# A change to a kernel

A Trainium2 kernel in raw Bass for eight cores. Each change is traced through the code before it is run; then its result is given, and at the end why.

## The inputs

From the reference program:

~~~python
D_MODEL = 1024
BATCH = 4
SEQ = 4096
DEPTH = 1
HEAD_DIM = 64
HEADS_PER_GROUP = 8
DILATION_GROUPS = ((128, 1), (512, 4), (2048, 16))
N_GROUPS = len(DILATION_GROUPS)
ATTN_QKV_WIDTH = N_GROUPS * HEADS_PER_GROUP * HEAD_DIM
ATTN_OUT_WIDTH = HEADS_PER_GROUP * HEAD_DIM
BAND_BLOCK = 128
ROPE_THETA = 10000.0
LRU_WIDTH = 1024
LRU_BLOCKS = 16
LRU_BLOCK_WIDTH = LRU_WIDTH // LRU_BLOCKS
CONV_WIDTH = 4
LRU_C = 8.0
N_BRANCHES = 2
SPLIT_SIZES = (ATTN_QKV_WIDTH, ATTN_QKV_WIDTH, ATTN_QKV_WIDTH, ATTN_OUT_WIDTH,
               LRU_WIDTH, LRU_WIDTH, N_BRANCHES * D_MODEL)
IN_WIDTH = sum(SPLIT_SIZES)
SPLIT_POINTS = [int(v) for v in np.cumsum(SPLIT_SIZES)[:-1]]
DEEPNORM_ALPHA = (2.0 * DEPTH) ** 0.25
DEEPNORM_BETA = (8.0 * DEPTH) ** -0.25
LN_EPS = 1e-5
NEG_INF = -1e30
def setup_inputs(seed: int = 0) -> dict:
    key = jax.random.key(seed)
    ks = jax.random.split(key, 16)
    L, D = DEPTH, D_MODEL
    x = jax.random.normal(ks[0], (BATCH, SEQ, D), jnp.float32)
    w_in = jax.random.normal(ks[1], (L, D, IN_WIDTH), jnp.float32) * D ** -0.5
    v_lo, v_hi = 2 * ATTN_QKV_WIDTH, 3 * ATTN_QKV_WIDTH
    col_scale = jnp.ones((IN_WIDTH,), jnp.float32).at[v_lo:v_hi].set(DEEPNORM_BETA)
    w_in = w_in * col_scale
    b_in = 0.02 * jax.random.normal(ks[2], (L, IN_WIDTH), jnp.float32)
    conv_w = jax.random.normal(ks[3], (L, CONV_WIDTH, LRU_WIDTH), jnp.float32) * CONV_WIDTH ** -0.5
    conv_b = 0.02 * jax.random.normal(ks[4], (L, LRU_WIDTH), jnp.float32)
    lru_wr = jax.random.normal(ks[5], (L, LRU_BLOCKS, LRU_BLOCK_WIDTH, LRU_BLOCK_WIDTH), jnp.float32) * LRU_BLOCK_WIDTH ** -0.5
    lru_br = 0.02 * jax.random.normal(ks[6], (L, LRU_WIDTH), jnp.float32)
    lru_wi = jax.random.normal(ks[7], (L, LRU_BLOCKS, LRU_BLOCK_WIDTH, LRU_BLOCK_WIDTH), jnp.float32) * LRU_BLOCK_WIDTH ** -0.5
    lru_bi = 0.02 * jax.random.normal(ks[8], (L, LRU_WIDTH), jnp.float32)
    a_c = jax.random.uniform(ks[9], (L, LRU_WIDTH), jnp.float32, 0.9, 0.999)
    a0 = a_c ** (1.0 / LRU_C)
    lru_lambda = jnp.log(a0) - jnp.log1p(-a0)
    w_attn_proj = jax.random.normal(ks[10], (L, ATTN_OUT_WIDTH, D), jnp.float32) * ATTN_OUT_WIDTH ** -0.5 * DEEPNORM_BETA
    w_lru_proj = jax.random.normal(ks[11], (L, LRU_WIDTH, D), jnp.float32) * LRU_WIDTH ** -0.5 * DEEPNORM_BETA
    w_out = jax.random.normal(ks[12], (L, D, D), jnp.float32) * D ** -0.5 * DEEPNORM_BETA
    b_out = 0.02 * jax.random.normal(ks[13], (L, D), jnp.float32)
    ln_gain = 1.0 + 0.02 * jax.random.normal(ks[14], (L, D), jnp.float32)
    ln_bias = 0.02 * jax.random.normal(ks[15], (L, D), jnp.float32)
    return {"x": x, "w_in": w_in, "b_in": b_in, "conv_w": conv_w, "conv_b": conv_b,
            "lru_wr": lru_wr, "lru_br": lru_br, "lru_wi": lru_wi, "lru_bi": lru_bi,
            "lru_lambda": lru_lambda, "w_attn_proj": w_attn_proj, "w_lru_proj": w_lru_proj,
            "w_out": w_out, "b_out": b_out, "ln_gain": ln_gain, "ln_bias": ln_bias}
~~~

## The kernel

This version passes the check below. Parts that the changes do not touch are left out, as marked.

~~~python
import contextlib
import numpy as np
import concourse.bass as bass
import concourse.mybir as mybir
from concourse.bass_utils import run_bass_kernel_spmd
F32 = mybir.dt.float32
BF16 = mybir.dt.bfloat16
AF = mybir.ActivationFunctionType
ALU = mybir.AluOpType
NT = 2048
ALPHA = 2.0 ** 0.25
LN_EPS = 1e-5
DILS = (1, 4, 16)
C_BIN, C_CW, C_CB, C_BR, C_BI, C_LAM, C_FLAG, C_ONE, C_MHALF, C_MONE, NCST = 0, 72, 104, 112, 120, 128, 136, 137, 138, 139, 140
D_HBIN, D_HBR, D_HBI, D_HSC, D_SC1, D_FBU, D_TMP, NCST2 = 0, 72, 80, 88, 96, 104, 112, 128
B_ID, B_PM, B_ONES, B_MASK, NCB = 0, 128, 256, 320, 1344
GROUP_HALO = {1: 128, 4: 512, 16: 2048}
def unit_slots(u):
    p, g = u // 3, u % 3
    d = DILS[g]
    out = []
    for j in range(4):
        if g == 0:
            out.append(("s", u, 36 + p, 4 + j, 0, 512))
        out += [("k", u, 12 + 4 * g + p, 4 + j, 0, 512), ("q", u, 4 * g + p, 4 + j, 0, 512)]
    if d == 16:
        out += [("k", u, 12 + 4 * g + p, j, 0, 512) for j in range(4)]
    else:
        out.append(("k", u, 12 + 4 * g + p, 3, 512 - GROUP_HALO[d], GROUP_HALO[d]))
    out += [("v", u, 24 + 4 * g + p, 4 * b, 4) for b in range(d // 4)] if d > 1 else [("v", u, 24 + p, 0, 1)]
    out += [("v", u, 24 + 4 * g + p, d + 4 * b, 4) for b in range(4)]
    return out
def schedule():
    ev = []
    at = 0
    for u in range(12):
        slots = unit_slots(u)
        n = len(slots)
        for i, slot in enumerate(slots):
            ev.append((float(at + i), slot))
            if u:
                ev += [(at + i + 0.1, ("step", u - 1, k)) for k in range(9) if k * n // 9 == i]
        at += n
    ev += [(at + 2.0 * k, ("step", 11, k)) for k in range(9)]
    first, pitch = 18.2, (at - 16.0) / 32
    for t in range(32):
        b = first + pitch * t
        if t % 4 == 0:
            ev.append((b - 0.1, ("dg", t // 4)))
        ev += [(b, ("u", t)), (b + 3, ("c", t)), (b + 5.5, ("r", t)), (b + 5.5, ("i", t)), (b + 6.5, ("e", t)), (b + 6.5, ("ic", t))]
        if t % 4 == 3:
            ev.append((b + 7.5, ("sq", t // 4)))
            ev += [(b + 9.0 + 1.5 * j, ("h", t - 3 + j)) for j in range(4)]
    base = at + 3.0
    for s in range(42):
        b = base + 4 * s
        mid = []
        if 0 <= s - 1 < 32:
            mid.append(("c", 32 + s - 1))
        if s < 32:
            mid.append(("u", 32 + s))
        if 0 <= s - 7 < 32:
            mid.append(("g", 32 + s - 7))
        if 0 <= s - 2 < 32:
            mid += [("r", 32 + s - 2), ("i", 32 + s - 2), ("e", 32 + s - 2)]
        if s % 4 == 0 and s < 32:
            mid.append(("dg", 8 + s // 4))
        if 0 <= s - 6 < 32:
            mid += [("z", 32 + s - 6), ("h", 32 + s - 6)]
        if 0 <= s - 2 < 32:
            mid.append(("ic", 32 + s - 2))
            if (s - 2) % 4 == 3:
                mid.append(("sq", 8 + (s - 2) // 4))
        if 4 <= s < 8:
            mid.append(("fin", s - 4))
        ev += [(b + 0.2 * i, m) for i, m in enumerate(mid)]
    return [e for _, e in sorted(ev, key=lambda pe: pe[0])]
EV = schedule()
PEKINDS = "skqvucriz"
SLOTS = [e for e in EV if e[0] in PEKINDS]
LAST_STEP = EV.index(("step", 11, 8))
N_PJ3 = sum(e[0] in PEKINDS for e in EV[:LAST_STEP])
AT = {e[:2]: n for n, e in enumerate(SLOTS) if e[0] in "ucriz"}
def chunk_of(e):
    if e[0] in "skqv":
        return e[2], 0
    if e[0] in "uz":
        return (40 if e[0] == "u" else 48) + (e[1] // 4) % 8, e[1] // 32
    return None
LOADS, BUF = [], {}
_first, _last = {}, {}
for _n, _e in enumerate(SLOTS):
    _key = ("bd", _e[1] // 4) if _e[0] in "ri" else chunk_of(_e)
    if _key is not None:
        _first.setdefault(_key, _n)
        _last[_key] = _n
_rings = ([], [], [])
for _key in sorted(_first, key=lambda key: _first[key]):
    _r = 2 if _key[0] == "bd" else 1 if 40 <= _key[0] < 48 and _key[1] == 0 else 0
    _size, _i = (4, 1, 2)[_r], len(_rings[_r])
    _done = _last[_rings[_r][_i - _size]] if _i >= _size else -1
    BUF[_key] = ((0, 4, 6)[_r] + _i % _size, _i // _size + 1)
    LOADS.append((_first[_key], BUF[_key][0], _key, _done))
    _rings[_r].append(_key)
PIECES, PIECE, PLAST = [], [], []
for _e in SLOTS:
    if _e[0] in "kq":
        if not PIECES or PIECES[-1] != _e[3:6]:
            PIECES.append(_e[3:6])
            PLAST.append(0)
        PIECE.append(len(PIECES) - 1)
        PLAST[-1] = len(PIECE)
UPIECE = [min(p for p, e in zip(PIECE, [e for e in SLOTS if e[0] in "kq"]) if e[1] == u) for u in range(12)]
def build():
    nc = bass.Bass("TRN2", target_bir_lowering=False)
    dt = lambda name, shape, kind="ExternalInput": nc.dram_tensor(name, shape, F32, kind=kind).ap()
    xT_d = dt("xT", [8, 128, 4096])
    xres_d = dt("xres", [16, 128, 1024])
    win_d = dt("win", [72, 128, 1024])
    cst_d = dt("cst", [128, NCST])
    cb_d = dt("cb", [128, NCB])
    vb_d = dt("vb", [12, 128, 128])
    tab_d = dt("tab", [8, 128, 1024])
    bd_d = dt("bd", [8, 128, 256])
    wap_d = dt("wap", [4, 128, 1024])
    wlp_d = dt("wlp", [8, 128, 1024])
    wo_d = dt("wo", [8, 128, 1024])
    bc_d = dt("bc", [3, 128, 1024])
    y_d = dt("y", [16, 128, 1024], kind="ExternalOutput")
    with contextlib.ExitStack() as st:
        sem = lambda name: st.enter_context(nc.semaphore(name))
        sb = lambda name, shape, dtp: st.enter_context(nc.sbuf_tensor("s_" + name, shape, dtp))
        ps = lambda name, shape, dtp: st.enter_context(nc.psum_tensor(name, shape, dtp))
        XT = sb("XT", [128, 8 * 4096], BF16)
        XTv = XT[:].rearrange("p (k t) -> p k t", k=8)
        AG = sb("AG", [128, 4 * NT], BF16)
        AGv = AG[:].rearrange("p (k t) -> p k t", k=4)
        cst = sb("cst", [128, NCST], F32)
        cst2 = sb("cst2", [128, NCST2], F32)
        CB = sb("CB", [128, NCB], BF16)
        NW = 6
        wbfs = sb("wbf", [128, NW * 1024], BF16)
        wbf = [wbfs[:, 1024 * i:1024 * i + 1024] for i in range(NW)]
        ARENA_F = 28688
        arena = sb("arena", [128, ARENA_F], F32)
        pA = [ps("pA%d" % i, [128, 512], F32) for i in range(2)]
        pB = ps("pB", [128, 512], F32)
        pSS = ps("pSS", [128, 1024], F32)
        pS = [pSS[:, 512 * i:512 * i + 512] for i in range(2)]
        pX = ps("pX", [128, 512], F32)
        pY = ps("pY", [128, 512], F32)
        pT = ps("pT", [128, 1024], BF16)
        pT32 = pT[:].bitcast(F32)
        XY = [pX[:, 0:512], pY[:, 0:512]]
        PJ = [pA[0][:, 0:512], pA[1][:, 0:512], pT32, pB[:, 0:512]]
        P8 = PJ + [pS[0], pS[1], pX[:, 0:512], pY[:, 0:512]]
        BANK = [n % 4 if n < N_PJ3 else (n - N_PJ3) % 8 for n in range(len(SLOTS))]
        BEFORE = [max([m for m in range(max(0, n - 12), n) if BANK[m] == BANK[n]], default=-1) for n in range(len(SLOTS))]
        class Carver:
            def __init__(self, off=0):
                self.off = off
            def f32(self, n):
                a = arena[:, self.off:self.off + n]
                self.off += n
                assert self.off <= ARENA_F, self.off
                return a
            def bf16(self, n):
                return self.f32(n // 2).bitcast(BF16)
# ... lines 169 to 171 left out
        ones64 = CB[:, B_ONES:B_ONES + 64]
        mask = lambda at: CB[:, B_MASK + at:B_MASK + at + 512]
        xcols = lambda kc, lo, cols: XTv[:, kc, lo:lo + cols]
        cv = Carver()
        ACC = cv.f32(4096)
        ACCv = ACC.rearrange("p (a t) -> p a t", a=2)
        NTB = 3
        TB = [cv.f32(1024) for _ in range(NTB)]
# ... lines 180 to 182 left out
        NKS = 2
# ... lines 184 to 186 left out
        sgt = cv.f32(512)
        vb = cv.f32(128)
        KM = [cv.bf16(2048) for _ in range(2)]
        KH = [cv.bf16(GROUP_HALO[d]) for d in DILS]
        QT = [cv.bf16(2048) for _ in range(2)]
        VM = [cv.bf16(2048) for _ in range(2)]
        VH = [cv.bf16(128 * d) for d in DILS]
        PP = [cv.bf16(1024) for _ in range(2)]
        def v_tile(u, tile):
            d = DILS[u % 3]
            return VH[u % 3][:, 128 * tile:128 * tile + 128] if tile < d else VM[u % 2][:, 128 * (tile - d):128 * (tile - d) + 128]
        def by_residue(ap, d, s, m0, m1):
            return ap[:, m0:m1] if d == 1 else ap.rearrange("p (m r) -> p r m", r=d)[:, s, m0:m1]
        def x_keys(kc, d, tile):
            if tile < d:
                s, t0 = tile, 2048 - 128 * d
            else:
                s, blk = (tile - d) // (16 // d), (tile - d) % (16 // d)
                t0 = 2048 + 128 * d * blk
            return by_residue(XTv[:, kc, :], d, s, t0 // d, t0 // d + 128)
        def acc_view(d, c):
            if d == 1:
                return ACCv[:, :, 256 * c:256 * c + 256]
            if d == 4:
                return ACCv.rearrange("p a (m r) -> p a r m", r=4)[:, :, c // 2, 256 * (c % 2):256 * (c % 2) + 256]
            return ACCv.rearrange("p a (m r) -> p a r m", r=16)[:, :, 2 * c:2 * c + 2, :]
        def xy_view(bank, d):
            return bank.rearrange("p (a r m) -> p a r m", a=2, r=2) if d == 16 else bank.rearrange("p (a t) -> p a t", a=2)
        cv = Carver(20480)
        UO = 8
# ... lines 217 to 219 left out
        DG = cv.bf16(4 * 128)
        BD = [cv.bf16(256) for _ in range(2)]
# ... lines 222 to 225 left out
        HG = cv.bf16(8 * NT)
# ... lines 227 to 233 left out
        WG = lambda i: XTv[:, i // 2, 1024 * (i % 2):1024 * (i % 2) + 1024]
        cv = Carver()
        WAP = cv.bf16(4096)
        WLP = [cv.bf16(4096), set0[0].bitcast(BF16)]
        WO = [set0[1].bitcast(BF16), set0[2].bitcast(BF16)]
# ... lines 239 to 248 left out
        YA, YB, OUT = [pX, pS[0]], [pY, pS[1]], [(pB[:, 0:512], pT32)]
        TAIL = [(pB[:, 0:512], pT32), (pA[0][:, 0:512], pA[1][:, 0:512]), (pX[:, 0:512], pY[:, 0:512]), (pS[0][:, 0:512], pS[1][:, 0:512])]
# ... lines 251 to 258 left out
        XORDER = (4, 5, 6, 7, 3, 2, 1, 0)
        d_cst = sem("d_cst")
        d_tab = [sem("d_tab%d" % i) for i in range(NTB)]
        d_vb = sem("d_vb")
        s_const = sem("s_const")
        s_lam = sem("s_lam")
        s_pj = sem("s_pj")
        s_ev = sem("s_ev")
        s_vk = sem("s_vk")
        s_sgz = sem("s_sgz")
        s_sg = sem("s_sg")
# ... lines 270 to 283 left out
        s_dg = sem("s_dg")
        s_c = sem("s_c")
        s_th = sem("s_th")
        s_ti = sem("s_ti")
        s_A = sem("s_A")
        s_M = sem("s_M")
        s_sq = sem("s_sq")
        s_ic = sem("s_ic")
        s_mm = sem("s_mm")
        s_h = sem("s_h")
        s_hi = sem("s_hi")
        s_zt = sem("s_zt")
        s_zz = sem("s_zz")
        s_hg = sem("s_hg")
        s_gA = sem("s_gA")
        s_gB = sem("s_gB")
        s_thA = sem("s_thA")
        s_thB = sem("s_thB")
        s_ya = sem("s_ya")
        s_yb = sem("s_yb")
        s_m1 = sem("s_m1")
        s_m2 = sem("s_m2")
        s_mg = sem("s_mg")
        d_bc = [sem("d_bc%d" % i) for i in range(3)]
        d_row = [sem("d_row%d" % i) for i in range(4)]
        d_y = [sem("d_y%d" % i) for i in range(4)]
        s_xb = sem("s_xb")
        s_o = sem("s_o")
        s_ysum = sem("s_ysum")
        s_bn = sem("s_bn")
        s_ag = sem("s_ag")
        s_ve = sem("s_ve")
        s_rs = sem("s_rs")
        s_yg = sem("s_yg")
        s_yo = sem("s_yo")
        NCONST = 5
        N_PJ = len(SLOTS)
        N_ROPE = len(PIECE)
        N_V = sum(e[0] == "v" for e in SLOTS)
        ROPES = [sum(e[0] in "kq" and e[1] <= u for e in SLOTS) for u in range(12)]
        VS = [sum(e[0] == "v" and e[1] <= u for e in SLOTS) for u in range(12)]
        HALO_DONE = 1 + max(n for n, e in enumerate(SLOTS) if e == ("u", 31) or (e[0] == "v" and e[3] < DILS[e[1] % 3]))
        pj = lambda kind, t: AT[kind, t] + 1
        MRG_END = [(s_thA, 32), (s_thB, 32), (s_m1, 32), (s_m2, 32)]
        def u_by_act(t):
            return t < 32 or t % 2 == 1
        def done_u(t):
            if t < 32:
                return s_ua, t + 1
            return (s_ua, 32 + (t - 31) // 2) if t % 2 else (s_u, (t - 30) // 2)
        def done_c(t):
            return (s_ca, t + 1) if t < 32 else (s_c, t - 31)
        def set_before(t):
            if t < 32:
                return t - 4
            return -1 if 36 <= t < 40 else t - 4 if t < 36 else t - 8
        def done_acc(step):
            u, c = step // 8, step % 8
            if u % 3 == 0:
                return s_acc0, 8 * (u // 3) + c + 1
            return s_acc, 16 * (u // 3) + 8 * (u % 3 - 1) + c + 1
        def sp_program(sp):
            sp.dma_start(out=cst[:], in_=cst_d[:, :]).then_inc(d_cst, 16)
            def piece(p):
                tile, lo, cols = PIECES[p]
                if p >= NTB:
                    sp.wait_ge(s_rope, PLAST[p - NTB])
                both = lambda ap: ap.rearrange("p (a c) -> p a c", a=2)[:, :, lo:lo + cols]
                sp.dma_start(out=both(TB[p % NTB]), in_=both(tab_d[tile])).then_inc(d_tab[p % NTB], 16)
            def pieces(lo, hi):
                for p in range(lo, hi):
                    if p < NTB:
                        sp.wait_ge(d_x[4 + p], 16)
                    piece(p)
                    if p - 3 in UPIECE:
                        u = UPIECE.index(p - 3)
                        if u:
                            sp.wait_ge(s_vk, VS[u - 1])
                        sp.dma_start(out=vb, in_=vb_d[u]).then_inc(d_vb, 16)
            pieces(0, 2)
            done, ev, i = 2, 0, 0
            for e in SLOTS:
                ev += e[0] in "skq"
                if e[0] not in ("k", "q"):
                    continue
                cols = e[5]
                sp.wait_ge(s_ev, ev)
                if i >= NKS:
                    sp.wait_ge(s_t2, i - NKS + 1)
                for b in range(2):
                    sp.dma_start(out=ks[i % NKS][b:128:2, 0:cols], in_=kn[i % NKN][1 - b:128:2, 0:cols]).then_inc(d_sw[i % NKS], 16)
                upto = done
                while upto < len(PIECES) and (upto < NTB or PLAST[upto - NTB] <= i - 1):
                    upto += 1
                pieces(done, upto)
                done = upto
                i += 1
            sp.wait_ge(s_hg, 32)
            sp.wait_ge(s_zz, 32)
            sp.wait_ge(s_h, 64)
            sp.wait_ge(s_ic, 64)
            sp.wait_ge(s_pj, N_PJ)
            for tt in range(4):
                sp.dma_start(out=row[tt], in_=xres_d[tt]).then_inc(d_row[tt], 16)
            for i in range(3):
                sp.dma_start(out=bcb[i], in_=bc_d[i]).then_inc(d_bc[i], 16)
            for tt in range(16):
                sp.wait_ge(s_yo, tt + 1)
                sp.dma_start(out=y_d[tt], in_=row[tt % 4]).then_inc(d_y[tt % 4], 16)
                if tt + 4 < 16:
                    sp.wait_ge(d_y[tt % 4], 16 * (tt // 4 + 1))
                    sp.dma_start(out=row[tt % 4], in_=xres_d[tt + 4]).then_inc(d_row[tt % 4], 16)
            for i in range(4):
                sp.wait_ge(d_y[i], 16 * 4)
        def pe_program(pe):
            xt_ready = set()
            def wait_x(lo, hi):
                for j in range(lo // 512, (hi - 1) // 512 + 1):
                    if j not in xt_ready:
                        xt_ready.add(j)
                        pe.wait_ge(d_x[j], 16)
            def mm8(dst, w, mov):
                for kc in range(8):
                    ins = pe.matmul(dst, lhsT=w[:, 128 * kc:128 * kc + 128], rhs=mov(kc), start=(kc == 0), stop=(kc == 7))
                return ins
            n = ev = vs = 0
            known = set()
            freed = []
            def blocks(u, c):
                d = DILS[u % 3]
                nb = 16 // d
                out = []
                for gb in (2 * c, 2 * c + 1):
                    s, b = gb // nb, gb % nb
                    out.append((s, 128 * b, s if b == 0 else d + gb - 1, d + gb))
                return d, out
            def scores(u, c):
                d, ((s0, m0, p0, c0), (s1, m1, p1, c1)) = blocks(u, c)
                step = 8 * u + c
                first = p0 < d
                def kcol(hh, s, m):
                    keys = by_residue(KH[u % 3], d, s, 0, 128) if m < 0 else by_residue(KM[u % 2], d, s, m, m + 128)
                    return keys[64 * hh:64 * hh + 64]
                qcol = lambda hh, s, m, cnt: by_residue(QT[u % 2], d, s, m, m + cnt)[64 * hh:64 * hh + 64]
                if step:
                    pe.wait_ge(s_ex, step)
                else:
                    pe.wait_ge(d_cb, 16)
                for hh in range(2):
                    pe.matmul(pS[hh], lhsT=ident, rhs=mask((0 if d == 16 else 256) if first else 512), start=True, stop=False)
                pe.wait_ge(s_rope, ROPES[u])
                for hh in range(2):
                    pe.matmul(pS[hh][:, 0:128], lhsT=kcol(hh, s0, m0 - 128), rhs=qcol(hh, s0, m0, 128), start=False, stop=False)
# ... lines 437 to 447 left out
            def weighted(u, c):
                d, ((s0, m0, p0, c0), (s1, m1, p1, c1)) = blocks(u, c)
                step = 8 * u + c
                bank, P2 = XY[step % 2], PP[step % 2]
                pe.wait_ge(s_vk, VS[u])
                pe.wait_ge(s_ex, step + 1)
                if step >= 2:
                    pe.wait_ge(*done_acc(step - 2))
                if s0 == s1:
                    parts = ((p0, 0, 128, 0), (c0, 128, 384, 0), (c1, 384, 512, 128))
                else:
                    parts = ((p0, 0, 128, 0), (c0, 128, 256, 0), (p1, 256, 384, 128), (c1, 384, 512, 128))
                for summed in range(2):
                    for i, (tile, lo, hi, at) in enumerate(parts):
                        for hh in range(2):
                            lhs = ones64 if summed else v_tile(u, tile)[:, 64 * hh:64 * hh + 64]
                            to = 256 * summed + at
                            ins = pe.matmul(bank[64 * hh:64 * hh + 64, to:to + hi - lo], lhsT=lhs, rhs=P2[:, 512 * hh + lo:512 * hh + hi],
                                            start=(summed == 0 and i == 0), stop=(summed == 1 and i == len(parts) - 1),
                                            skip_group_check=True)
                ins.then_inc(s_pv, 1)
            def take_bank(n):
                if BEFORE[n] >= 0:
                    pe.wait_ge(*freed[BEFORE[n]])
                if n >= N_PJ3:
                    if BANK[n] in (4, 5):
                        pe.wait_ge(s_ex, 96)
                    if BANK[n] >= 6:
                        pe.wait_ge(*done_acc(88 + BANK[n]))
                return P8[BANK[n]]
            for e in EV:
                kind = e[0]
                if kind == "step":
                    if e[2]:
                        weighted(e[1], e[2] - 1)
                    if e[2] < 8:
                        scores(e[1], e[2])
                if kind not in PEKINDS:
                    continue
                key = chunk_of(e)
                if key is not None:
                    w = wbf[BUF[key][0]]
                    if key not in known:
                        known.add(key)
                        pe.wait_ge(d_w[BUF[key][0]], 16 * BUF[key][1])
                bank = take_bank(n)
                if kind == "v":
# ... lines 495 to 507 left out
                    vs += 1
                    freed.append((s_vk, vs))
                elif kind in "skq":
                    lo, cols = 512 * e[3] + e[4], e[5]
                    wait_x(lo, lo + cols)
                    mm8(bank[:, 0:cols], w, lambda kc: xcols(kc, lo, cols)).then_inc(s_pj, 1)
                    ev += 1
                    freed.append((s_ev, ev))
                elif kind == "u":
                    t = e[1]
                    lo = 512 * (t % 4) + 2048 * (t // 32)
                    wait_x(lo, lo + 512)
                    mm8(bank, w, lambda kc: xcols(kc, lo, 512)).then_inc(s_pj, 1)
                    freed.append(done_u(t))
                elif kind == "z":
                    t = e[1]
                    lo = 2048 + 512 * (t % 4)
                    mm8(bank, w, lambda kc: xcols(kc, lo, 512)).then_inc(s_pj, 1)
                    freed.append((s_zz, t - 31))
                elif kind == "c":
                    t = e[1]
# ... lines 529 to 537 left out
                    ins.then_inc(s_pj, 1)
                    freed.append(done_c(t))
                else:
                    t = e[1]
                    b, use = BUF["bd", t // 4]
                    pe.wait_ge(d_bd[b - 6], 16 * use)
                    pe.wait_ge(*done_c(t))
                    at = 0 if kind == "r" else 128
                    pe.matmul(bank, lhsT=BD[b - 6][:, at:at + 128], rhs=Ct[t % 2][:], start=True, stop=True).then_inc(s_pj, 1)
                    freed.append((s_th, t + 1) if kind == "r" else (s_ti, t + 1))
                n += 1
            def output(tt, banks, freed):
                for hf in range(2):
                    pe.wait_ge(s_mg, 8 * (tt // 4) + 8)
                    if tt == 0:
                        pe.wait_ge(d_wo, 16 * 8)
                    if freed:
                        pe.wait_ge(s_ysum, freed)
                    for kc in range(8):
                        ins = pe.matmul(banks[hf], lhsT=MGv[(tt // 4) % 2][:, kc, 128 * (tt % 4):128 * (tt % 4) + 128],
                                        rhs=WO[kc // 4][:, 1024 * (kc % 4) + 512 * hf:1024 * (kc % 4) + 512 * hf + 512],
                                        start=(kc == 0), stop=(kc == 7))
                    ins.then_inc(s_o, 1)
# ... lines 561 to 567 left out
            for j in range(4):
                sl = slice(512 * j, 512 * j + 512)
                for dc in range(8):
# ... lines 571 to 598 left out
                    t += 1
                    if j and dc % 2 == 1:
                        tt = 4 * (j - 1) + dc // 2
                        output(tt, OUT[0], 2 * tt)
# ... lines 603 to 606 left out
        def act_program(act):
# ... lines 608 to 614 left out
            def acc_first(u, c):
                step = 8 * u + c
                act.wait_ge(s_pv, step + 1)
                if u >= 3:
                    act.wait_ge(s_fin, 12 * (u // 3 - 1) + 3 * (c // 2) + 3)
                act.activation(out=acc_view(1, c), in_=xy_view(XY[step % 2], 1), func=AF.Identity).then_inc(s_acc0, 1)
            def exps(u, c):
                step = 8 * u + c
                act.wait_ge(s_S, step + 1)
                if step >= 2:
                    act.wait_ge(s_pv, step - 1)
                act.activation(out=PP[step % 2], in_=pSS[:, 0:1024], func=AF.Exp, scale=0.125).then_inc(s_ex, 1)
            for e in EV:
                kind = e[0]
                if kind in PEKINDS:
                    src = P8[BANK[n]]
                    n += 1
                if kind == "step":
                    u, k = e[1], e[2]
                    if k and u % 3 == 0:
                        acc_first(u, k - 1)
                    if k < 8:
                        exps(u, k)
                elif kind == "s":
# ... lines 639 to 643 left out
                    sg += 1
                elif kind in "kq":
                    cols = e[5]
                    act.wait_ge(s_pj, n)
# ... lines 648 to 652 left out
                    rope += 1
                elif kind == "u" and u_by_act(e[1]):
                    t = e[1]
                    ch = (t // 4) % 8
                    dst = Us[:, UO + 512 * (t % 4):UO + 512 * (t % 4) + 512]
                    act.wait_ge(s_pj, n)
                    if t >= 4:
                        act.wait_ge(s_pj, pj("c", t - 3))
                        act.wait_ge(s_ed, min(9, (t - 4) // 4 + 2))
                    if t < 32:
                        act.activation(out=dst, in_=src, func=AF.Identity, bias=col2(D_FBU + ch), scale=col(C_FLAG)).then_inc(s_ua, 1)
# ... lines 664 to 672 left out
                elif kind in ("r", "i", "e"):
# ... lines 674 to 676 left out
                    if kind == "r":
                        act.wait_ge(s_pj, n)
                        if t == 36:
                            act.wait_ge(s_rope, N_ROPE)
                            act.wait_ge(s_vk, N_V)
                            act.wait_ge(s_sg, 16)
                        if was >= 0:
                            act.wait_ge(s_h, was + 1)
                        act.activation(out=As[st_][:, sl], in_=src, func=AF.Tanh, bias=col2(D_HBR + ch), scale=0.5).then_inc(s_th, 1)
                    elif kind == "i":
                        act.wait_ge(s_pj, n)
                        if was >= 0:
                            act.wait_ge(s_h, was + (1 if was % 4 == 3 else 2))
                            if was < 32 and was % 4 == 3:
                                act.wait_ge(s_hi, was // 4 + 1)
                            if was >= 32:
# ... lines 693 to 722 left out
        def dve_program(dve):
            dve.wait_ge(d_cst, 16)
            ts = lambda lo, hi, src, f: dve.tensor_scalar(out=cst2[:, lo:hi], in0=src, scalar1=f, scalar2=None, op0=ALU.mult)
            ts(D_HBIN, D_HBIN + 72, cst[:, C_BIN:C_BIN + 72], 0.5).then_inc(s_const, 1)
            ts(D_HBR, D_HBR + 16, cst[:, C_BR:C_BR + 16], 0.5).then_inc(s_const, 1)
# ... lines 728 to 731 left out
            dve.wait_ge(s_const, NCONST)
            n = rope = sg = ev = vs = 0
            pend = []
            LAG = 2
            def rotary(i, u, kind, tile, c0, cols):
                p = PIECE[i]
                dve.wait_ge(d_tab[p % NTB], 16 * (p // NTB + 1))
                dve.wait_ge(d_sw[i % NKS], 32 * (i // NKS + 1))
# ... lines 740 to 751 left out
                else:
                    at = 512 * tile + c0 - (2048 - GROUP_HALO[DILS[u % 3]])
                    dst = KH[u % 3][:, at:at + cols]
                dve.tensor_tensor(out=dst, in0=t1[i % NT1][:, 0:cols], in1=t2[:, 0:cols], op=ALU.add).then_inc(s_rope, 1)
            def accumulate(u, c):
                step = 8 * u + c
                d = DILS[u % 3]
                dst = acc_view(d, c)
                dve.wait_ge(s_pv, step + 1)
                dve.wait_ge(s_acc0, 8 * (u // 3) + 8)
                if u % 3 == 2:
                    dve.wait_ge(s_acc, 16 * (u // 3) + 8)
                dve.tensor_tensor(out=dst, in0=dst, in1=xy_view(XY[step % 2], d), op=ALU.add).then_inc(s_acc, 1)
            def finish(pair, q):
                i = 12 * pair + 3 * q
                x, y = ACC[:, 512 * q:512 * q + 512], ACC[:, 2048 + 512 * q:2560 + 512 * q]
                sl = slice(512 * q, 512 * q + 512)
                dve.wait_ge(s_acc, 16 * pair + 16)
                dve.reciprocal(out=y, in_=y).then_inc(s_fin, 1)
                dve.wait_ge(s_fin, i + 1)
                dve.tensor_tensor(out=x, in0=x, in1=y, op=ALU.mult).then_inc(s_fin, 1)
                dve.wait_ge(s_fin, i + 2)
                dve.wait_ge(s_sg, 4 * pair + 4)
                dve.scalar_tensor_tensor(out=AGv[:, pair, sl], in0=x, scalar=0.5, in1=AGv[:, pair, sl], op0=ALU.mult,
                                         op1=ALU.mult).then_inc(s_fin, 1)
            dve.memset(Us[:, 0:UO], 0.0).then_inc(s_ed, 1)
            for e in EV:
                kind = e[0]
                if kind in PEKINDS:
                    src = P8[BANK[n]]
                    n += 1
                if kind == "step":
                    u, k = e[1], e[2]
                    if k and u % 3:
                        accumulate(u, k - 1)
                    if u % 3 == 2 and k == 8 and u < 11:
                        finish(u // 3, 0)
                    if u % 3 == 0 and u and k in (1, 3, 5):
                        finish(u // 3 - 1, (k + 1) // 2)
                elif kind == "fin":
                    finish(3, e[1])
                elif kind == "v":
                    u, tile, cols = e[1], e[3], e[4]
                    dve.wait_ge(s_pj, n)
                    dve.wait_ge(d_vb, 16 * (u + 1))
                    if u >= 2:
                        dve.wait_ge(s_pv, 8 * (u - 1))
                    d = DILS[u % 3]
                    dst = VH[u % 3][:, 128 * tile:128 * tile + 128 * cols] if tile < d else VM[u % 2][:, 128 * (tile - d):128 * (tile - d) + 128 * cols]
                    dve.tensor_tensor(out=dst.rearrange("p (a c) -> p a c", c=128), in0=src[:, 0:128 * cols].rearrange("p (a c) -> p a c", c=128),
                                      in1=vb.unsqueeze(1).to_broadcast([128, cols, 128]), op=ALU.add).then_inc(s_vk, 1)
                    vs += 1
                elif kind == "s":
                    sl = slice(512 * (e[3] - 4), 512 * (e[3] - 4) + 512)
                    dve.wait_ge(s_sgz, sg + 1)
                    ev += 1
                    dve.wait_ge(s_ev, ev)
                    dve.scalar_tensor_tensor(out=AGv[:, e[1] // 3, sl], in0=sgt[:], scalar=1.0, in1=sgz[:], op0=ALU.add,
                                             op1=ALU.mult).then_inc(s_sg, 1)
                    sg += 1
                elif kind == "dg":
# ... lines 813 to 818 left out
                    for tap in range(4):
                        dve.tensor_scalar(out=DG[:, 128 * tap:128 * tap + 128], in0=ident, scalar1=col(C_CW + ch * 4 + tap),
                                          scalar2=None, op0=ALU.mult).then_inc(s_dg, 1)
                elif kind == "u" and not u_by_act(e[1]):
                    t = e[1]
                    ch, j = (t // 4) % 8, t % 4
                    dst = Us[:, UO + 512 * j:UO + 512 * j + 512]
                    if t >= 32 and j == 0:
                        dve.wait_ge(s_pj, pj("c", t - 4))
                        dve.wait_ge(s_ed, 9 + (t - 32) // 4 - 1)
# ... lines 829 to 831 left out
                    dve.wait_ge(s_ed, 9)
                    dve.tensor_scalar(out=dst, in0=src, scalar1=col(C_BIN + 40 + ch), scalar2=None, op0=ALU.add).then_inc(s_u, 1)
                elif kind == "c" and e[1] < 32:
                    if e[1] % 4 == 3:
                        ch = e[1] // 4
                        dve.wait_ge(s_ua, e[1] + 1)
                        dve.tensor_copy(out=edge[:, 4 * ch:4 * ch + 3], in_=Us[:, UO + 2045:UO + 2048]).then_inc(s_ed, 1)
                elif kind == "c":
# ... lines 840 to 842 left out
                    if t >= 2:
                        dve.wait_ge(s_pj, pj("i", t - 2))
                        dve.wait_ge(s_ic, t - 1)
                    dve.tensor_scalar(out=Ct[t % 2][:], in0=src, scalar1=col(C_CB + ch), scalar2=None, op0=ALU.add).then_inc(s_c, 1)
                elif kind == "ic":
                    t = e[1]
# ... lines 849 to 852 left out
                elif kind == "h":
# ... lines 854 to 862 left out
                    if j:
                        first = ICs[st_][:, 512 * j - 1:512 * j]
                    elif t < 32:
                        first = 0.0
                    else:
                        dve.wait_ge(s_hi, ch + 1)
                        first = hin[:, ch:ch + 1]
                    dve.wait_ge(s_mm, t + 1)
                    dve.tensor_tensor_scan(out=ICs[st_][:, sl], data0=As[st_][:, sl], data1=Ms[st_][:, sl], initial=first, op0=ALU.mult,
                                           op1=ALU.add).then_inc(s_h, 1)
                    if t < 32 and j == 3:
                        dve.wait_ge(s_h, t + 1)
                        dve.tensor_scalar(out=hin[:, ch:ch + 1], in0=ICs[st_][:, 2047:2048], scalar1=col(C_FLAG), scalar2=None,
                                          op0=ALU.mult).then_inc(s_hi, 1)
                elif kind == "g":
# ... lines 878 to 893 left out
                if kind in PEKINDS:
                    while pend and n - pend[0][0] >= LAG:
                        rotary(*pend.pop(0)[1])
                    if kind in "kq":
                        pend.append((n, (rope, e[1], kind, e[3], e[4], e[5])))
                        rope += 1
                        ev += 1
            def residual(tt):
                x = row[tt % 4]
                dve.wait_ge(d_row[tt % 4], 16 * (tt // 4 + 1))
                dve.wait_ge(d_bc[0], 16)
                dve.scalar_tensor_tensor(out=x, in0=x, scalar=ALPHA, in1=bcb[0], op0=ALU.mult, op1=ALU.add).then_inc(s_xb, 1)
            def moments(tt, banks):
# ... lines 907 to 919 left out
                dve.wait_ge(s_ag, tt + 1)
                dve.tensor_scalar(out=m[:, 2:3], in0=m[:, 1:2], scalar1=LN_EPS, scalar2=None, op0=ALU.add).then_inc(s_ve, 1)
            def normalise(tt):
                x, m = row[tt % 4], mv[tt % 2]
                dve.wait_ge(s_ysum, 2 * tt + 2)
                dve.wait_ge(s_ag, tt + 1)
                dve.wait_ge(d_bc[1], 16)
                dve.scalar_tensor_tensor(out=x, in0=x, scalar=m[:, 0:1], in1=bcb[1], op0=ALU.subtract, op1=ALU.mult).then_inc(s_yg, 1)
                dve.wait_ge(s_rs, tt + 1)
                dve.wait_ge(s_yg, tt + 1)
                dve.wait_ge(d_bc[2], 16)
                dve.scalar_tensor_tensor(out=x, in0=x, scalar=m[:, 3:4], in1=bcb[2], op0=ALU.mult, op1=ALU.add).then_inc(s_yo, 1)
            dve.wait_ge(s_hg, 32)
            for t in range(32):
                j, dc = t // 8, t % 8
                dve.wait_ge(s_thA, t + 1)
                dve.wait_ge(s_ya, t + 1)
                dve.scalar_tensor_tensor(out=th[0][t % 2], in0=th[0][t % 2], scalar=1.0, in1=YA[t % 2][:, 0:512], op0=ALU.add,
                                         op1=ALU.mult).then_inc(s_m1, 1)
                dve.wait_ge(s_thB, t + 1)
                dve.wait_ge(s_yb, t + 1)
                dve.scalar_tensor_tensor(out=th[1][t % 2], in0=th[1][t % 2], scalar=1.0, in1=YB[t % 2][:, 0:512], op0=ALU.add,
                                         op1=ALU.mult).then_inc(s_m2, 1)
                dve.wait_ge(s_m1, t + 1)
                dve.wait_ge(s_m2, t + 1)
                if dc == 0 and j >= 2:
                    dve.wait_ge(s_o, 8 * (j - 2) + 8)
                dve.tensor_tensor(out=MGv[j % 2][:, dc, :], in0=th[0][t % 2], in1=th[1][t % 2], op=ALU.add).then_inc(s_mg, 1)
                if t == 8:
                    residual(0)
                if t >= 10 and dc % 2 == 0:
                    moments((t - 10) // 2, OUT[0])
                if t >= 10 and dc % 2 == 1:
                    normalise((t - 11) // 2)
                    residual((t - 11) // 2 + 1)
            for tt in range(11, 16):
                moments(tt, OUT[0] if tt < 12 else TAIL[tt - 12])
                normalise(tt)
                if tt < 15:
                    residual(tt + 1)
        def pool_program(pool):
            def load(i):
                first, b, key, done = LOADS[i]
                if done >= 0:
                    pool.wait_ge(s_pj, done + 1)
                if b >= 6:
                    pool.dma_start(out=BD[b - 6], in_=bd_d[key[1] % 8]).then_inc(d_bd[b - 6], 16)
                else:
                    pool.dma_start(out=wbf[b], in_=win_d[key[0]]).then_inc(d_w[b], 16)
            def load_x(t):
                pool.dma_start(out=XTv[:, :, 512 * t:512 * t + 512], in_=xT_d[t].rearrange("p (k c) -> p k c", k=8)).then_inc(d_x[t], 16)
            load(0)
            load_x(4)
            load(1)
            load(2)
            load_x(5)
            pool.dma_start(out=CB[:], in_=cb_d[:, :]).then_inc(d_cb, 16)
            n = rope = ev = 0
            nextl = 3
            xnext = [6, 7, 3, 2, 1, 0]
            xprev = {6: 4, 7: 5, 3: 6, 2: 7, 1: 3, 0: 2}
            for e in SLOTS:
                kind = e[0]
                if xnext and kind in "kqv":
                    pool.wait_ge(d_x[xprev[xnext[0]]], 16)
                    load_x(xnext.pop(0))
                while nextl < len(LOADS) and LOADS[nextl][3] < n and LOADS[nextl][0] < n + 40 and rope < N_ROPE:
                    load(nextl)
                    nextl += 1
                ev += kind in "skq"
                if kind in "kq":
                    c0, cols, p = e[4], e[5], PIECE[rope]
                    pool.wait_ge(d_tab[p % NTB], 16 * (p // NTB + 1))
                    pool.wait_ge(s_ev, ev)
                    if rope >= NT1:
                        pool.wait_ge(s_rope, rope - NT1 + 1)
                    pool.tensor_tensor(out=t1[rope % NT1][:, 0:cols], in0=kn[rope % NKN][:, 0:cols], in1=TB[p % NTB][:, c0:c0 + cols],
                                       op=ALU.mult).then_inc(s_t1, 1)
                    rope += 1
                n += 1
            def early(i):
                if i < 16:
                    if i == 0:
                        pool.wait_ge(s_pj, HALO_DONE)
                    pool.dma_start(out=WG(i), in_=win_d[56 + i // 2 + 8 * (i % 2)]).then_inc(d_wg[i // 2], 16)
                elif i < 20:
                    if i == 16:
                        pool.wait_ge(s_fin, 48)
                    pool.dma_start(out=WAP[:, 1024 * (i - 16):1024 * (i - 16) + 1024], in_=wap_d[i - 16]).then_inc(d_wap, 16)
                else:
                    pool.dma_start(out=WLP[0][:, 1024 * (i - 20):1024 * (i - 20) + 1024], in_=wlp_d[i - 20]).then_inc(d_wlp, 16)
            done = 0
            for i in range(nextl, len(LOADS)):
                load(i)
                if LOADS[i][0] > HALO_DONE + 10:
                    for _ in range(2):
                        if done < 24:
                            early(done)
                            done += 1
            for i in range(done, 24):
# ... lines 1020 to 1034 left out
            def _(e):
                sp_program(e)
            @block.tensor
            def _(e):
                pe_program(e)
            @block.scalar
            def _(e):
                act_program(e)
            @block.vector
            def _(e):
                dve_program(e)
            @block.gpsimd
            def _(e):
                pool_program(e)
    return nc
def _rope_tables(pos0):
    half = 32
    inv_freq = (10000.0 ** (-np.arange(half, dtype=np.float32) / half)).astype(np.float32)
    pos = np.arange(pos0, pos0 + 2048, dtype=np.float32)
    ang = pos[None, :] * inv_freq[:, None]
    cos = np.cos(ang).astype(np.float32)
    sin = np.sin(ang).astype(np.float32)
    p = np.arange(128)
    i = (p % 64) // 2
    sign = np.where(p % 2 == 0, -1.0, 1.0).astype(np.float32)
    return cos[i], sin[i] * sign[:, None]
def _consts_bf(flag):
    cb = np.zeros((128, NCB), np.float32)
    cb[:, B_ID:B_ID + 128] = np.eye(128, dtype=np.float32)
    cb[:, B_ONES:B_ONES + 64] = 1.0
    k = np.arange(128)[:, None]
    q = np.arange(128)[None, :]
    NEG = -1000.0
    cur = np.where(k <= q, 0.0, NEG).astype(np.float32)
    prev = np.where(k >= q, 0.0, NEG).astype(np.float32)
    halo = prev if flag > 0.5 else np.full_like(prev, NEG)
    cb[:, B_MASK:] = np.concatenate([halo, cur, halo, cur, prev, cur, prev, cur], axis=1)
    return cb
_NC_CACHE = {}
def kernel(x, w_in, b_in, conv_w, conv_b, lru_wr, lru_br, lru_wi, lru_bi, lru_lambda,
# ... lines 1075 to 1078 left out
    order = np.arange(9216)
    order[:3072] = (np.arange(24)[:, None] * 128 + turn[None, :]).reshape(3072)
    W = f(w_in)[0][:, order]
    b_rows = f(b_in)[0][order]
    win_l = f(W.reshape(8, 128, 72, 128).transpose(2, 1, 0, 3).reshape(72, 128, 1024))
    colmaj = lambda v, n: f(np.asarray(v, np.float32).reshape(n, 128).T)
    bd = np.zeros((2, 8, 128, 128), np.float32)
    for t, wsrc in enumerate((f(lru_wr)[0], f(lru_wi)[0])):
        for ch in range(8):
            bd[t, ch, 0:64, 0:64] = wsrc[2 * ch]
# ... lines 1089 to 1095 left out
    bv = f(b_in)[0][3072:4608].reshape(3, 4, 128).transpose(1, 0, 2).reshape(12, 1, 128)
    vb = f(np.broadcast_to(bv, (12, 128, 128)))
    cw = f(conv_w)[0]
    in_maps = []
    for c in range(8):
# ... lines 1101 to 1119 left out
        chh, shh = _rope_tables(0)
        in_maps.append({
            "xT": f(xT.reshape(8, 128, 8, 512).transpose(2, 1, 0, 3).reshape(8, 128, 4096)),
            "xres": f(xm.reshape(16, 128, 1024)),
# ... lines 1124 to 1132 left out
            "bc": bc,
            "vb": vb,
        })
    if "nc" not in _NC_CACHE:
        _NC_CACHE["nc"] = build()
    res = run_bass_kernel_spmd(_NC_CACHE["nc"], in_maps, core_ids=list(range(8)))
# ... lines 1139 to 1144 left out
~~~

## The check

Each version is built for the chip and then run in the instruction-level simulator with its race detector on. The run must end, and the outputs must be finite and agree with the reference within bounds. A version can fail by a data race, a semaphore race, a deadlock, NaN or inf, wrong values, a read of memory that it has not written, or a refusal by the build. The simulator fills memory that was never written with NaN and refuses most reads of bytes that still belong to an earlier tile.

## Change 1, to the kernel above

~~~diff
--- before.py
+++ after.py
@@ -33,16 +33,19 @@
 def schedule():
     ev = []
     at = 0
-    for u in range(12):
-        slots = unit_slots(u)
+    both = [slot for j in range(4) for u in range(2) for slot in unit_slots(u) if slot[0] != "v" and slot[3] == 4 + j]
+    both += [slot for u in range(2) for slot in unit_slots(u) if slot[0] != "v" and slot[3] < 4]
+    both += [slot for slot in unit_slots(0) if slot[0] == "v"]
+    units = [(None, both), (0, [slot for slot in unit_slots(1) if slot[0] == "v"])] + [(u - 1, unit_slots(u)) for u in range(2, 12)]
+    for inner, slots in units:
         n = len(slots)
         for i, slot in enumerate(slots):
             ev.append((float(at + i), slot))
-            if u:
-                ev += [(at + i + 0.1, ("step", u - 1, k)) for k in range(9) if k * n // 9 == i]
+            if inner is not None:
+                ev += [(at + i + 0.1, ("step", inner, k)) for k in range(9) if k * n // 9 == i]
         at += n
     ev += [(at + 2.0 * k, ("step", 11, k)) for k in range(9)]
-    first, pitch = 18.2, (at - 16.0) / 32
+    first, pitch = 26.2, (at - 24.0) / 32
     for t in range(32):
         b = first + pitch * t
         if t % 4 == 0:
@@ -94,13 +97,18 @@
     if _key is not None:
         _first.setdefault(_key, _n)
         _last[_key] = _n
-_rings = ([], [], [])
+_rings, _held, _uses = ([], [], []), {}, {}
 for _key in sorted(_first, key=lambda key: _first[key]):
     _r = 2 if _key[0] == "bd" else 1 if 40 <= _key[0] < 48 and _key[1] == 0 else 0
     _size, _i = (4, 1, 2)[_r], len(_rings[_r])
-    _done = _last[_rings[_r][_i - _size]] if _i >= _size else -1
-    BUF[_key] = ((0, 4, 6)[_r] + _i % _size, _i // _size + 1)
-    LOADS.append((_first[_key], BUF[_key][0], _key, _done))
+    _b = (0, 4, 6)[_r] + _i % _size
+    if _r == 0:
+        _b = _i if _i < 5 else (_i - 5) % 4
+    _done = _held.get(_b, -1)
+    _uses[_b] = _uses.get(_b, 0) + 1
+    BUF[_key] = (_b, _uses[_b])
+    LOADS.append((_first[_key], _b, _key, _done))
+    _held[_b] = _last[_key]
     _rings[_r].append(_key)
 PIECES, PIECE, PLAST = [], [], []
 for _e in SLOTS:
@@ -110,7 +118,8 @@
             PLAST.append(0)
         PIECE.append(len(PIECES) - 1)
         PLAST[-1] = len(PIECE)
-UPIECE = [min(p for p, e in zip(PIECE, [e for e in SLOTS if e[0] in "kq"]) if e[1] == u) for u in range(12)]
+_kq = [e for e in SLOTS if e[0] in "kq"]
+VBAT = [3, 4] + [min(p for p, e in zip(PIECE, _kq) if e[1] == u) + 3 for u in range(2, 12)]
 def build():
     nc = bass.Bass("TRN2", target_bir_lowering=False)
     dt = lambda name, shape, kind="ExternalInput": nc.dram_tensor(name, shape, F32, kind=kind).ap()
@@ -320,7 +329,7 @@
         N_PJ = len(SLOTS)
         N_ROPE = len(PIECE)
         N_V = sum(e[0] == "v" for e in SLOTS)
-        ROPES = [sum(e[0] in "kq" and e[1] <= u for e in SLOTS) for u in range(12)]
+        ROPES = [1 + max(i for i, e in enumerate([e for e in SLOTS if e[0] in "kq"]) if e[1] <= u) for u in range(12)]
         VS = [sum(e[0] == "v" and e[1] <= u for e in SLOTS) for u in range(12)]
         HALO_DONE = 1 + max(n for n, e in enumerate(SLOTS) if e == ("u", 31) or (e[0] == "v" and e[3] < DILS[e[1] % 3]))
         pj = lambda kind, t: AT[kind, t] + 1
@@ -355,8 +364,8 @@
                     if p < NTB:
                         sp.wait_ge(d_x[4 + p], 16)
                     piece(p)
-                    if p - 3 in UPIECE:
-                        u = UPIECE.index(p - 3)
+                    if p in VBAT:
+                        u = VBAT.index(p)
                         if u:
                             sp.wait_ge(s_vk, VS[u - 1])
                         sp.dma_start(out=vb, in_=vb_d[u]).then_inc(d_vb, 16)
@@ -970,14 +979,14 @@
                 pool.dma_start(out=XTv[:, :, 512 * t:512 * t + 512], in_=xT_d[t].rearrange("p (k c) -> p k c", k=8)).then_inc(d_x[t], 16)
             load(0)
             load_x(4)
-            load(1)
-            load(2)
+            for i in range(1, 5):
+                load(i)
             load_x(5)
             pool.dma_start(out=CB[:], in_=cb_d[:, :]).then_inc(d_cb, 16)
             n = rope = ev = 0
-            nextl = 3
-            xnext = [6, 7, 3, 2, 1, 0]
-            xprev = {6: 4, 7: 5, 3: 6, 2: 7, 1: 3, 0: 2}
+            nextl = 5
+            xnext = [6, 7, 3, 0, 1, 2]
+            xprev = {6: 4, 7: 5, 3: 6, 0: 7, 1: 3, 2: 0}
             for e in SLOTS:
                 kind = e[0]
                 if xnext and kind in "kqv":
~~~

### Trace

1. Hunks in diff order.
 - `schedule()`: units 0 and 1 are interleaved in `both`; unit 0's `v` slots follow; unit 1's `v` slots carry unit 0's steps; `first` becomes 26.2.
 - Ring code: the fifth ring-0 chunk goes to `wbf[4]`, and `_held` / `_uses` track each buffer.
 - `VBAT` replaces `UPIECE`.
 - `ROPES` becomes 1 + the last rope index of units up to u.
 - `sp_program`: `vb` is loaded where `p in VBAT`, behind `s_vk`.
 - `pool_program`: loads 0 to 4 are issued up front, and the halo x tiles go in the order 3, 0, 1, 2.

2. Slot order by hand. Unit 0 (d = 1) has `s` 36, `k` 12 and `q` 0; unit 1 (d = 4) has `k` 16 and `q` 4. For each j, `both` gives s, k, q, k, q, so j = 0 is slots 0 to 4, j = 1 slots 5 to 9, j = 2 slots 10 to 14, j = 3 slots 15 to 19. The slots with `slot[3] < 4` are `k` 12 (tile 3, lo 384, 128 columns) at slot 20 and `k` 16 (tile 3, 0, 512) at slot 21. Unit 0's `v` slots, tiles 0, 1, 5, 9, 13, are 22 to 26. The first `u` event is at 26.2, so nothing interrupts slots 0 to 26. Total slots stay at 27 + 5 = 32 for the two units.

3. Weight buffers: is a chunk overwritten while still in use? Ring-0 order is 36, 12, 0, 16, 4, then 24, 28, 20, 8, 32. Chunk 4 sits in `wbf[4]` with last use at slot 19; chunk (40, 0) takes the same buffer with `_done = _held.get(_b, -1)` = 19 and use count 2, so the PE waits for 32 on `d_w[4]`. Chunk 24 goes to buffer 0 after slot 15 and is needed at 22; chunk 28 to buffer 1 after slot 20; 20 to buffer 2 after 17; 8 to buffer 3 after 21. `pool.wait_ge(s_pj, done + 1)` orders each load after its last reader. No hole here: each `done` is below the new chunk's first slot, and the guard `LOADS[nextl][3] < n` holds a load back until the pool has issued the ropes of the slots up to `done`, so the pool does not block itself on a load.

4. x tiles: does `xprev` name only tiles already issued? Tiles 4 and 5 go up front. Slot 1 waits for 4 and loads 6, slot 2 waits for 5 and loads 7, slot 3 waits for 6 and loads 3, slot 4 waits for 7 and loads 0, slot 6 waits for 3 and loads 1, slot 7 waits for 0 and loads 2. Each predecessor was issued earlier. SP's piece 2 waits on `d_x[6]`, issued before the pool's first rope wait. The chain moves.

5. `ROPES`: rope indices in slot order are 0 to 15 for the tiles 4 to 7, 16 for unit 0's halo, 17 for unit 1's halo. `ROPES[0]` = 17 and `ROPES[1]` = 18. A count by unit alone would have given 9 for unit 0, which is too few with the units mixed; the new formula covers every earlier rope.

6. Pieces. A new piece starts when `PIECES[-1] != e[3:6]`. All four k/q slots of a tile share (tile, 0, 512), so piece 0 is tile 4 with `PLAST` 4, piece 1 tile 5 with 8, piece 2 tile 6 with 12, piece 3 tile 7 with 16, piece 4 (3, 384, 128) with 17, piece 5 (3, 0, 512) with 18, piece 6 is unit 2's first. `VBAT` is [3, 4, 9, ...].

7. When does SP reach piece 4, and what does it wait for there? `pieces(0, 2)` runs first. At i = 0, `upto < NTB` admits piece 2. Piece 3 needs `PLAST[0] <= i - 1`, that is i = 5; there `u` = 0 and `vb` is loaded with no `s_vk` wait. Piece 4 needs `PLAST[1]` = 8 <= i - 1, so it is admitted at i = 9. `piece(4)` waits for `s_rope` >= 8, which ropes 0 to 7 supply. Then `p in VBAT` gives u = 1, and `sp.wait_ge(s_vk, VS[u - 1])` waits for `VS[0]`, which is 5: all of unit 0's `v` evictions.

8. Can those five evictions happen while SP stands at i = 9? SP has issued the swap DMAs for ropes 0 to 9 only. The swap for rope 10 comes in the next trip of the same loop, after the wait. On the DVE, rope 10 is the k/q entry at slot 13 (j = 2, third k/q of five slots: slots 11, 12, 13, 14 carry ropes 8, 9, 10, 11). It is pended with n = 14 and popped when `n - pend[0][0] >= LAG`, at n = 16, so after slot 15 is handled. `rotary` then executes `dve.wait_ge(d_sw[i % NKS], 32 * (i // NKS + 1))`: `d_sw[0]` >= 192. Ropes 0, 2, 4, 6, 8 give 5 × 32 = 160, so it needs rope 10's swap.

9. Is there a way around for the DVE? The `v` branch that does `.then_inc(s_vk, 1)` handles slots 22 to 26, later in the DVE's own program than the rotary of rope 10. The waits are instructions in the DVE's stream, and the Trainium skill's PSUM page calls the VectorE queue strict FIFO, so slot 22's add cannot overtake. The only printed increment of `s_vk` is that branch, and the PE's own use `freed.append((s_vk, vs))` counts one per `v` slot, so no other source is implied. `d_sw` is raised only by SP's swap DMAs.

10. The cycle is therefore: SP waits for `s_vk` = 5; `s_vk` needs the DVE past rope 10; rope 10 needs an SP DMA that follows the SP wait. It uses no timing assumption. In the unchanged program unit 1's `vb` load sat at piece 8, admitted only after unit 1's ropes began, when unit 0's `v` slots were already behind.

11. Could something fail before that? The omitted part of `act_program` holds the `kn` reuse waits, which are not visible and are not guessed at. Banks still rotate over 4 with `BEFORE` waiting on the previous use. The `vb` tile at u = 0 is written before any `v` reads it, behind `d_vb`. Nothing printed shows a race among slots 0 to 15. Every operand shape and space is unchanged, so no build refusal appears.

12. Weighing: the reshuffled weights, x tiles and rope counts hold up in the printed lines. The `vb` reload for unit 1 at piece 4 stalls SP at i = 9 on work that needs SP's own later swaps, on every schedule. The forecast is a hang, early in the run.

Verdict before the run: it deadlocks (chance of passing: 3 in 100).

### Result

The version deadlocked.

~~~text
DeadlockException: Deadlock detected!
simulate(): machine quiescent with 5 timeline(s) still parked — deadlock:
  Core 0: SP waits for DVE, DVE waits for SP.
  Core 0: SP is stuck at I-96 (EventSemaphore, just before kernel.py:371): s_vk (Sem137) is 0 and must be >= 5. DVE I-12590 (TensorTensor, kernel.py:810) would add 1, but comes 43 instructions after I-12547, where DVE is stuck; 71 more instructions would add to it.
  Core 0: DVE is stuck at I-12547 (EventSemaphore, just before kernel.py:751): d_sw0 (Sem141) is 160 and must be >= 192. SP I-100 (DMACopy, kernel.py:383) would add 16, but comes 4 instructions after I-96, where SP is stuck; 109 more instructions would add to it.
  Core 0: ACT is stuck at I-10353 (EventSemaphore, just before kernel.py:660): d_sw0 (Sem141) is 160 and must be >= 192. SP I-100 (DMACopy, kernel.py:383) would add 16, but comes 4 instructions after I-96, where SP is stuck; 109 more instructions would add to it.
  Core 0: PE is stuck at I-953 (EventSemaphore, just before kernel.py:416): s_ev (Sem136) is 17 and must be >= 18. ACT I-10354 (Activation, kernel.py:660) would add 1, but comes 1 instruction after I-10353, where ACT is stuck; 118 more instructions would add to it.
  Core 0: PL is stuck at I-15897 (EventSemaphore, just before kernel.py:1005): s_rope (Sem144) is 10 and must be >= 11. DVE I-12552 (TensorTensor, kernel.py:764) would add 1, but comes 5 instructions after I-12547, where DVE is stuck; 109 more instructions would add to it.
~~~

## Trying a fix

Steps 7 to 10 found it: SP's `s_vk` wait for 5 is `VS[0]` at piece 4, and DVE's `d_sw0` 192 is rope 10's later swap. Unit 1's `vb` must follow swap 17 yet precede rope 18; piece 6, admitted at i = 17, is the only such place.

~~~diff
--- before.py
+++ after.py
@@ -120,5 +120,5 @@
         PLAST[-1] = len(PIECE)
 _kq = [e for e in SLOTS if e[0] in "kq"]
-VBAT = [3, 4] + [min(p for p, e in zip(PIECE, _kq) if e[1] == u) + 3 for u in range(2, 12)]
+VBAT = [3, 6] + [min(p for p, e in zip(PIECE, _kq) if e[1] == u) + 3 for u in range(2, 12)]
 def build():
     nc = bass.Bass("TRN2", target_bir_lowering=False)
~~~

Piece 6 needs `PLAST[3]` = 16 <= i - 1, so SP waits for `s_vk` only after issuing swap 17. Tables 4 and 5 are out by then, so the DVE can finish ropes 16 and 17 and unit 0's five evictions. Unit 1's `v` slots precede rope 18 and get their `vb`. Entry 9 for unit 2 stays distinct. The remaining risk is a fault that the early hang hid, in the shifted `u` schedule or in left-out waits. Chance of passing: 87 in 100.

The patched version passed the check.

The pass confirms that the wait for unit 0's five `v` evictions can stand after swap 17; the patched version was not run on a chip. The patch cures the fault and keeps the interleaving; no other printed `VBAT` entry needs mending. One wording is too wide: "the only such place" holds among pieces only, since a `vb` load written after `done = upto` in the trip i = 17 would also follow swap 17 and precede rope 18.

## Why change 1 failed

The rule comes from the code: each engine's stream is in order, so a wait must not stand in front of work in its own stream that the awaited increment needs. Before the change, unit 1's reload sat at piece 8, admitted at i = 12, when unit 0's nine ropes and its `v` slots already preceded. By inference a chip would hang too, since the cycle holds whatever the timing, but the version was not run on one; the Trainium skill's page on debugging hangs lists an unsatisfiable set of semaphore waits.

The trace in hindsight. The forecast was right. Steps 7 to 9 decided it, and they hold: the stop at i = 9, the missing swap of rope 10 and the DVE's in-order stream are what the run reported. Step 11 left the `kn` reuse waits open as unseen; the result shows ACT parked on the same missing swap, a follower of the cycle and not another cause. PE waits for the eviction of slot 17, so it stands at slot 21, and unit 0's `v` projections were not yet issued. The pass of the patched version bears out steps 3 to 6: weight buffers, x tiles, `ROPES` and pieces needed no repair.

To carry over. When a reordering moves a buffer reload that waits for consumers, check that the issuing queue has no work left behind that wait which those consumers' earlier instructions need.
